# Deferring the routing-weight exponents and splitting the last low-part subtraction around the rank and dispatch steps

A Trainium2 kernel in raw Bass, reviewed for correctness before it was run.

## The reference

~~~python
import jax, jax.numpy as jnp
from jax import lax
import numpy as np
D_MODEL = 1024
BATCH = 1
SEQ = 128
DEPTH = 1
DEC_BATCH = 1
DEC_SEQ = 256
PAST_LEN = 128
GRID_W = 64
D_MIX = D_MODEL
D_RNN = D_MIX // 2
D_FOURIER = D_MIX - D_RNN
RNN_HEADS = 8
RNN_HEAD_DIM = D_RNN // RNN_HEADS
CONV_W = 4
CONV_LEFT = 2
RG_C = 8.0
FOURIER_GROUPS = 4
FOURIER_GROUP_DIM = D_FOURIER // FOURIER_GROUPS
D_IN = 2 * D_RNN + D_FOURIER
N_GROUPS = 4
EXPERTS_PER_GROUP = 4
N_EXPERTS = N_GROUPS * EXPERTS_PER_GROUP
TOP_K = 2
D_EXPERT = D_MODEL // 2
ALPHA = (2.0 * DEPTH) ** 0.25
BETA = (8.0 * DEPTH) ** -0.25
LN_EPS = 1e-5
N_MOD = 6
kernel_name = "hybrid_rglru_fnet_hmoe_flow_step"
def layer_norm(x, g, b):
    xf = x.astype(jnp.float32)
    mu = jnp.mean(xf, axis=-1, keepdims=True)
    var = jnp.mean(jnp.square(xf - mu), axis=-1, keepdims=True)
    y = (xf - mu) * lax.rsqrt(var + LN_EPS)
    return (y * g.astype(jnp.float32) + b.astype(jnp.float32)).astype(x.dtype)
def pos_embed_2d(n, d, dtype):
    rows = n // GRID_W
    r = jnp.repeat(jnp.arange(rows, dtype=jnp.float32), GRID_W)
    col = jnp.tile(jnp.arange(GRID_W, dtype=jnp.float32), rows)
    q = d // 4
    freqs = 1.0 / (10000.0 ** (jnp.arange(q, dtype=jnp.float32) / q))
    ar = r[:, None] * freqs[None]
    ac = col[:, None] * freqs[None]
    emb = jnp.concatenate([jnp.sin(ar), jnp.cos(ar), jnp.sin(ac), jnp.cos(ac)], axis=-1)
    return emb.astype(dtype)
def centred_conv(x, w, b):
    n = x.shape[1]
    xp = jnp.pad(x, ((0, 0), (CONV_LEFT, CONV_W - 1 - CONV_LEFT), (0, 0)))
    out = xp[:, 0:n] * w[0]
    for k in range(1, CONV_W):
        out = out + xp[:, k:k + n] * w[k]
    return out + b
def block_diag(x, w, b):
    bsz, n, _ = x.shape
    xh = x.reshape(bsz, n, RNN_HEADS, RNN_HEAD_DIM)
    y = jnp.einsum('bnhi,hij->bnhj', xh, w).reshape(bsz, n, D_RNN)
    return y + b
def _lin_combine(left, right):
    a1, b1 = left
    a2, b2 = right
    return a1 * a2, a2 * b1 + b2
def rglru_scan(x, wa, ba, wi, bi, lam, h0, reverse):
    xf = x.astype(jnp.float32)
    r = jax.nn.sigmoid(block_diag(x, wa, ba).astype(jnp.float32))
    i = jax.nn.sigmoid(block_diag(x, wi, bi).astype(jnp.float32))
    log_a = -RG_C * r * jax.nn.softplus(-lam.astype(jnp.float32))
    a = jnp.exp(log_a)
    mult = jnp.sqrt(-jnp.expm1(2.0 * log_a))
    bt = mult * i * xf
    h0f = h0.astype(jnp.float32)
    if reverse:
        bt = bt.at[:, -1].add(a[:, -1] * h0f)
    else:
        bt = bt.at[:, 0].add(a[:, 0] * h0f)
    _, h = lax.associative_scan(_lin_combine, (a, bt), axis=1, reverse=reverse)
    final = h[:, 0] if reverse else h[:, -1]
    return h.astype(x.dtype), final.astype(x.dtype)
def rglru_bidir(x, wa, ba, wi, bi, lam, h0):
    hf, sf = rglru_scan(x, wa[0], ba[0], wi[0], bi[0], lam[0], h0[:, 0], False)
    hb, sb = rglru_scan(x, wa[1], ba[1], wi[1], bi[1], lam[1], h0[:, 1], True)
    return hf + hb, jnp.stack([sf, sb], axis=1)
def fourier_mix(x, w, b):
    bsz, n, _ = x.shape
    xg = x.reshape(bsz, n, FOURIER_GROUPS, FOURIER_GROUP_DIM).astype(jnp.float32)
    f = jnp.fft.fft2(xg, axes=(1, 3), norm='ortho').real.astype(x.dtype)
    y = jnp.einsum('bngi,gij->bngj', f, w).reshape(bsz, n, D_FOURIER)
    return y + b
def hier_moe(h, wg, bg, we, be, w_gate, w_up, w_down):
    bsz, n, d = h.shape
    t = h.reshape(bsz * n, d)
    ntok = t.shape[0]
    pg = jax.nn.softmax((t @ wg + bg).astype(jnp.float32), axis=-1)
    g = jnp.argmax(pg, axis=-1)
    p_top = jnp.take_along_axis(pg, g[:, None], axis=-1)
    le = (t @ we + be).astype(jnp.float32).reshape(ntok, N_GROUPS, EXPERTS_PER_GROUP)
    le_g = jnp.take_along_axis(le, g[:, None, None], axis=1)[:, 0]
    pe = jax.nn.softmax(le_g, axis=-1)
    v, idx = lax.top_k(pe, TOP_K)
    v = v / jnp.sum(v, axis=-1, keepdims=True)
    w_k = p_top * v
    eidx = g[:, None] * EXPERTS_PER_GROUP + idx
    comb = jnp.sum(jax.nn.one_hot(eidx, N_EXPERTS, dtype=jnp.float32) * w_k[..., None], axis=1)
    hg = jnp.einsum('td,edf->tef', t, w_gate)
    hu = jnp.einsum('td,edf->tef', t, w_up)
    hid = jax.nn.silu(hg) * hu * comb[..., None].astype(t.dtype)
    out = jnp.einsum('tef,efd->td', hid, w_down)
    return out.reshape(bsz, n, d)
def trunk_layer(x, mod, h0, p):
    sh1, sc1, g1, sh2, sc2, g2 = [mod[:, k, None, :] for k in range(N_MOD)]
    h = x * (1.0 + sc1) + sh1
    u = h @ p['w_in']
    xr = u[..., :D_RNN]
    gr = u[..., D_RNN:2 * D_RNN]
    xf = u[..., 2 * D_RNN:]
    xr = centred_conv(xr, p['conv_w'], p['conv_b'])
    yr, states = rglru_bidir(xr, p['rg_wa'], p['rg_ba'], p['rg_wi'], p['rg_bi'], p['rg_lam'], h0)
    yr = yr * jax.nn.gelu(gr)
    yf = fourier_mix(xf, p['fn_w'], p['fn_b'])
    mix = jnp.concatenate([yr, yf], axis=-1) @ p['w_out']
    x = layer_norm(ALPHA * x + g1 * mix, p['ln1_g'], p['ln1_b'])
    h2 = x * (1.0 + sc2) + sh2
    y2 = hier_moe(h2, p['router_g_w'], p['router_g_b'], p['router_e_w'], p['router_e_b'],
                  p['ex_w_gate'], p['ex_w_up'], p['ex_w_down'])
    x = layer_norm(ALPHA * x + g2 * y2, p['ln2_g'], p['ln2_b'])
    return x, states
def setup_inputs(seed: int = 0) -> dict:
    key = jax.random.key(seed)
    ks = jax.random.split(key, 40)
    f32 = jnp.float32
    def nrm(k, shape, s):
        return jax.random.normal(k, shape, f32) * s
    lam_u = jax.random.uniform(ks[13], (DEPTH, 2, D_RNN), f32, 0.9, 0.999)
    return {
        'x_prompt': nrm(ks[0], (BATCH, SEQ, D_MODEL), 1.0),
        'x_sample': nrm(ks[1], (DEC_BATCH, DEC_SEQ, D_MODEL), 1.0),
        'state_rglru': nrm(ks[2], (DEC_BATCH, DEPTH, 2, D_RNN), 0.5),
        'c': nrm(ks[3], (DEC_BATCH, D_MODEL), 1.0),
        'c_ctx': nrm(ks[4], (D_MODEL,), 1.0),
        'ln_in_g': 1.0 + nrm(ks[5], (D_MODEL,), 0.02),
        'ln_in_b': nrm(ks[6], (D_MODEL,), 0.02),
        'w_ada': nrm(ks[7], (DEPTH, D_MODEL, N_MOD * D_MODEL), 0.5 * D_MODEL ** -0.5),
        'b_ada': nrm(ks[8], (DEPTH, N_MOD * D_MODEL), 0.02),
        'w_in': nrm(ks[9], (DEPTH, D_MODEL, D_IN), D_MODEL ** -0.5),
        'conv_w': nrm(ks[10], (DEPTH, CONV_W, D_RNN), CONV_W ** -0.5),
        'conv_b': nrm(ks[11], (DEPTH, D_RNN), 0.02),
        'rg_wa': nrm(ks[12], (DEPTH, 2, RNN_HEADS, RNN_HEAD_DIM, RNN_HEAD_DIM), RNN_HEAD_DIM ** -0.5),
        'rg_ba': nrm(ks[14], (DEPTH, 2, D_RNN), 0.02),
        'rg_wi': nrm(ks[15], (DEPTH, 2, RNN_HEADS, RNN_HEAD_DIM, RNN_HEAD_DIM), RNN_HEAD_DIM ** -0.5),
        'rg_bi': nrm(ks[16], (DEPTH, 2, D_RNN), 0.02),
        'rg_lam': jnp.log(lam_u) - jnp.log1p(-lam_u),
        'fn_w': nrm(ks[17], (DEPTH, FOURIER_GROUPS, FOURIER_GROUP_DIM, FOURIER_GROUP_DIM), FOURIER_GROUP_DIM ** -0.5),
        'fn_b': nrm(ks[18], (DEPTH, D_FOURIER), 0.02),
        'w_out': nrm(ks[19], (DEPTH, D_MIX, D_MODEL), BETA * D_MIX ** -0.5),
        'ln1_g': 1.0 + nrm(ks[20], (DEPTH, D_MODEL), 0.02),
        'ln1_b': nrm(ks[21], (DEPTH, D_MODEL), 0.02),
        'router_g_w': nrm(ks[22], (DEPTH, D_MODEL, N_GROUPS), D_MODEL ** -0.5),
        'router_g_b': nrm(ks[23], (DEPTH, N_GROUPS), 0.01),
        'router_e_w': nrm(ks[24], (DEPTH, D_MODEL, N_EXPERTS), D_MODEL ** -0.5),
        'router_e_b': nrm(ks[25], (DEPTH, N_EXPERTS), 0.01),
        'ex_w_gate': nrm(ks[26], (DEPTH, N_EXPERTS, D_MODEL, D_EXPERT), D_MODEL ** -0.5),
        'ex_w_up': nrm(ks[27], (DEPTH, N_EXPERTS, D_MODEL, D_EXPERT), D_MODEL ** -0.5),
        'ex_w_down': nrm(ks[28], (DEPTH, N_EXPERTS, D_EXPERT, D_MODEL), BETA * D_EXPERT ** -0.5),
        'ln2_g': 1.0 + nrm(ks[29], (DEPTH, D_MODEL), 0.02),
        'ln2_b': nrm(ks[30], (DEPTH, D_MODEL), 0.02),
    }
def reference(x_prompt, x_sample, state_rglru, c, c_ctx, ln_in_g, ln_in_b, w_ada, b_ada, w_in,
              conv_w, conv_b, rg_wa, rg_ba, rg_wi, rg_bi, rg_lam, fn_w, fn_b, w_out, ln1_g, ln1_b,
              router_g_w, router_g_b, router_e_w, router_e_b, ex_w_gate, ex_w_up, ex_w_down,
              ln2_g, ln2_b):
    n_lat = x_sample.shape[1]
    xp = layer_norm(x_prompt, ln_in_g, ln_in_b)
    xs = layer_norm(x_sample + pos_embed_2d(n_lat, D_MODEL, x_sample.dtype)[None], ln_in_g, ln_in_b)
    silu_c = jax.nn.silu(c)
    silu_ctx = jax.nn.silu(c_ctx)[None]
    new_states = []
    for l in range(DEPTH):
        p = {
            'w_in': w_in[l], 'conv_w': conv_w[l], 'conv_b': conv_b[l],
            'rg_wa': rg_wa[l], 'rg_ba': rg_ba[l], 'rg_wi': rg_wi[l], 'rg_bi': rg_bi[l], 'rg_lam': rg_lam[l],
            'fn_w': fn_w[l], 'fn_b': fn_b[l], 'w_out': w_out[l], 'ln1_g': ln1_g[l], 'ln1_b': ln1_b[l],
            'router_g_w': router_g_w[l], 'router_g_b': router_g_b[l],
            'router_e_w': router_e_w[l], 'router_e_b': router_e_b[l],
            'ex_w_gate': ex_w_gate[l], 'ex_w_up': ex_w_up[l], 'ex_w_down': ex_w_down[l],
            'ln2_g': ln2_g[l], 'ln2_b': ln2_b[l],
        }
        mod_ctx = (silu_ctx @ w_ada[l] + b_ada[l]).reshape(1, N_MOD, D_MODEL)
        mod_lat = (silu_c @ w_ada[l] + b_ada[l]).reshape(-1, N_MOD, D_MODEL)
        h0_ctx = jnp.zeros((xp.shape[0], 2, D_RNN), xp.dtype)
        xp, st_ctx = trunk_layer(xp, mod_ctx, h0_ctx, p)
        new_states.append(st_ctx)
        xs, _ = trunk_layer(xs, mod_lat, state_rglru[:, l], p)
    new_state_rglru = jnp.stack(new_states, axis=1)
    return (xp, xs, new_state_rglru)
_drawn_inputs = setup_inputs
def setup_inputs(seed=0):
    import zlib
    import numpy as np
    out = dict(_drawn_inputs(seed))
    spreads = {}
    factors = {'state_rglru': 6.233,
     'rg_ba': 8.0,
     'rg_bi': 6.576,
     'fn_b': 25.2,
     'ln1_g': 2.905,
     'ln1_b': 2.694,
     'router_g_b': 21.77,
     'router_e_b': 41.8,
     'ln2_g': 8.628,
     'ln2_b': 8.138}
    for name, (base, spread) in spreads.items():
        noise = np.random.default_rng([zlib.crc32(name.encode()), seed]).standard_normal(out[name].shape)
        drawn = base * np.exp(spread * noise) if base else spread * noise
        out[name] = __import__('jax').numpy.asarray(drawn.astype(out[name].dtype))
    for name, factor in factors.items():
        out[name] = (out[name] * factor).astype(out[name].dtype)
    return out
~~~

## The kernel before

This version passed the check below.

Parts that the change does not touch are left out, as marked.

~~~python
from contextlib import ExitStack
import numpy as np
import concourse.bass as bass
from concourse import mybir
F32 = mybir.dt.float32
F32R = mybir.dt.float32r
BF16 = mybir.dt.bfloat16
I32 = mybir.dt.int32
ALU = mybir.AluOpType
ACT = mybir.ActivationFunctionType
AX = mybir.AxisListType
P = 128
D = 1024
KD = D // P
SEQ = 128
LAT = 256
TOK = SEQ + LAT
NT = TOK // P
DR = D // 2
CR = DR // P
FG = 4
NE = 16
NG = 4
EPG = NE // NG
FE = D // 2
KF = FE // P
GRID_W = 64
ALPHA = 2.0 ** 0.25
LN_EPS = 1e-5
W = SEQ + 3 + LAT + 1
TC = [0, SEQ + 3, SEQ + 3 + P]
SEG = [(0, SEQ), (SEQ + 3, LAT)]
SEGC = [(0, SEQ), (SEQ, LAT)]
XW = W + 3
UNIT = 4096
RING = 6
SLOTS = 7
NP1 = 17
HALF = P // 2
CAP = P
PASSES = TOK // CAP
NSLOT = 2 * TOK
HS = NSLOT // 2
XCOL = NSLOT + CAP
NU = 3 * NE
LAST = NE - 1
G2_AT = NE - 3
WROW_AT = 4
C_ID = 0
C_BLK = 128
C_LG = C_BLK + 5 * 3 * 4
C_ROW = C_LG + NG + NE
C_SEG = C_ROW + 4
C_IOTA = C_SEG + 3 * NE
NCONST = C_IOTA + NSLOT
F_CH, F_CTX, F_LAT = 0, 256, 384
F_TRI = F_LAT + 2 * LAT
NDFT = F_TRI + 2 * P
A_C, A_CTX, A_BADA, A_LNG, A_LNB, A_CW, A_CB, A_L1G, A_L1B, NA = 0, 8, 16, 64, 72, 80, 96, 100, 108, 116
B_BA, B_BI, B_LAM, B_ST, B_FB, NB = 0, 8, 16, 24, 32, 36
SH1, SC1, G1, SH2, SC2, G2 = range(6)
def constants():
# ... lines 63 to 69 left out
    c[:, C_SEG:C_SEG + 3 * NE] = (np.arange(3 * NE) % NE != 0)
    for q in range(NG + NE):
        c[q::32, C_LG + q] = 1
    def dft(n):
# ... lines 74 to 86 left out
    k = np.tile(np.arange(GRID_W, dtype=np.float32), LAT // GRID_W)[:, None] * freqs[None]
    pos = np.concatenate([np.sin(r), np.cos(r), np.sin(k), np.cos(k)], axis=-1).astype(np.float32)
    return c, f, pos
def build(nc, t):
    ctx = ExitStack()
    with ctx:
        def sem(name):
            return ctx.enter_context(nc.semaphore(name))
# ... lines 95 to 97 left out
        RB = UNIT * 4
# ... lines 99 to 132 left out
        wr = keep("wr", [P, KD, 32])
        rb = keep("rb", [P, NG + NE])
        lg = keep("lg", [P, NT, NG + NE])
        router0 = place[0]
        rt = keep("rt", [P, 8, NT, NE])
        rs = keep("rs", [P, 12, NT])
        seltmp = at("seltmp", router0, [P, TOK])
        A0 = place[0]
        tts3 = at("tts3", A0 + 6144, [P, NT, D])
        tts = [tts3[:, i, :] for i in range(NT)]
        h2T = at("h2T", A0 + 18432, [P, KD, TOK])
        h2H = at("h2H", A0 + 30720, [P, NT, D], F32R)
        h2L = at("h2L", A0 + 43008, [P, NT, D], F32R)
        B0 = A0 + 39296
        rows0 = A0 + 55296
# ... lines 148 to 178 left out
        Z = at("Z", o, [P, 2, TOK]); o += 2 * TOK * 4
# ... lines 180 to 185 left out
        rows = at("rows", rows0, [P, 8, D])
        strow = at("strow", rows0 + 4 * D * 4, [P, P])
        o = A0
        gtmp = at("gtmp", o, [P, 3, 4, W])
# ... lines 190 to 201 left out
        PS = ctx.enter_context(nc.psum_tensor("PS", [P, 8, 512], F32))
        s = {n: sem(n) for n in (
# ... lines 204 to 207 left out
            "g1_out g1_in mod2_out sc2_in sh2_in "
            "x1_done h2_done mod2_done h2hi h2lo h2T_ps h2T_sb lg_ps assign_done rank_ps route_done "
            "pos_pool p1_used state_done st_ps st_row st_out tri_done dve_step act_step pool_step "
            "pw_done selA_done sel_done prow_ps prow_sb disp_ps disp_sb tail0 lgp_ps lgp_sb wr_zero io_done comb_done "
            "unit_used xs_ready sg_done silu_done hid_done ht_ps hts_done yh_done yl_done selA2 selT_done "
# ... lines 213 to 237 left out
        WIN_UNIT = [2, 5, 6]
        used_before = {RING: 1, RING + 1: 2, RING + 2: 5, RING + 3: 5}
        GATE_WITHIN = {5: 1, 6: 3, 10: 5, 11: 7}
        GATE_AFTER = {4: 0, 5: 2, 9: 4, 10: 6}
        ADA = [(SH1, 0), (SC1, 0), (SH1, 1), (SC1, 1), (G1, 0), (G1, 1), (SH2, 0), (SH2, 1), (SC2, 0), (SC2, 1),
               (G2, 0), (G2, 1)]
        ADA_GROUPS = [(0,), (1,), (2, 3), (4, 5), (6, 7, 8, 9), (10, 11)]
        ADA_BANK = [6, 6, 4, 5, 4, 3]
        GROUP_OF = {n: g for g, group in enumerate(ADA_GROUPS) for n in group}
        ADA_UNIT = [0, 1, 3, 4, 7, 8, 9, 10, 11, 12, 15, 16]
        ADA_COUNT = [1, 2, 3, 4, 8, 9, 10, 11, 12, 13, 16, 17]
# ... lines 249 to 280 left out
        COLS_BANK = [7, 0, 7, 7, 7, 7]
# ... lines 282 to 333 left out
        def _(act):
# ... lines 335 to 348 left out
            for q, c0 in enumerate((A_CTX, A_C)):
                act.activation(cond[:, :, q], cols[:, c0:c0 + KD], ACT.Exp, scale=-1.0).then_inc(s["cond_done"], 1)
            act.activation(spl[:, 0, :], cols[:, NA + B_LAM:NA + B_LAM + 8], ACT.Abs).then_inc(s["act_step"], 1)
            n_step[0] += 1
            act.wait_ge(s["act_step"], n_step[0])
            act.activation(spl[:, 1, :], spl[:, 0, :], ACT.Exp, scale=-1.0).then_inc(s["cond_done"], 1)
            def ada_rows(g):
                act.wait_ge(s["p1_used"], ADA_COUNT[ADA_GROUPS[g][-1]])
# ... lines 357 to 373 left out
            def gate(it):
# ... lines 375 to 388 left out
                act.activation(v_, tr, ACT.Tanh, bias=sc, scale=sc).then_inc(s["ta_done"], 1)
                act.activation(a_, tr, ACT.Exp, bias=sc, scale=sc).then_inc(s["ta_done"], 1)
                act.wait_ge(s["ta_done"], 2 * it + 2)
                act.activation(tr, a_, ACT.Square).then_inc(s["sq_done"], 1)
# ... lines 393 to 457 left out
            def h2_copies(i):
                act.wait_ge(s["h2T_ps"], i + 1)
                act.copy(h2T[:, :, i * P:(i + 1) * P], PS[:, 2 * i:2 * i + 2, :].rearrange("p a (k n) -> p (a k) n", n=P))\
                    .then_inc(s["h2T_sb"], 1)
            def h2_high(i):
                act.wait_ge(s["h2_done"], i + 1)
                if i == 0:
                    act.wait_ge(s["p1_used"], 15)
                act.copy(h2H[:, i, :], tts[i]).then_inc(s["h2hi"], 1)
            def logit_copies(i):
                act.wait_ge(s["lgp_ps"], i + 1)
                act.copy(mrow[:, i * P:(i + 1) * P], PS[:, 6 + i % 2, i * P:(i + 1) * P]).then_inc(s["lgp_sb"], 1)
            root(NT + 1)
            h2_copies(0)
            h2_copies(1)
            act.wait_ge(s["modT_ps"], 5)
            logit_copies(0)
            logit_copies(1)
            root(NT + 2)
            h2_high(0)
            h2_high(1)
            h2_copies(2)
            logit_copies(2)
            h2_high(2)
            act.wait_ge(s["lg_ps"], 1)
            ada_rows(5)
            act.wait_ge(s["assign_done"], 2)
            act.activation(rt[:, 6, :, 0:NG], rt[:, 5, :, 0:NG], ACT.Exp).then_inc(s["pos_pool"], 1)
            act.activation(rs[:, 5, :], rs[:, 4, :], ACT.Exp).then_inc(s["pos_pool"], 1)
            counts = {}
            def x_in(e):
                n = counts[e] = tokens_of(act, e)
                off = act.value_load(cnt[0:1, 1 + NE + e:2 + NE + e], min_val=0, max_val=NSLOT)
                dst = xs[e % 2]
                if e == 0:
                    act.wait_ge(s["disp_sb"], KD)
                    act.wait_ge(s["sel_done"], 2 * NT)
                    act.wait_ge(s["tail0"], 1)
                if e == 1:
                    act.wait_ge(s["disp_sb"], 2 * KD)
                if e >= 2:
                    used(act, unit(e - 2, 1))
                def few():
                    act.copy(dst[:, 0:KD // 2, 0:HALF], xTa[:, :, bass.ds(off, HALF)])
                    act.copy(dst[:, KD // 2:, 0:HALF], xTb[:, :, bass.ds(off, HALF)]).then_inc(s["xs_ready"], 1)
                def many():
                    act.copy(dst[:, 0:KD // 2, :], xTa[:, :, bass.ds(off, CAP)])
                    act.copy(dst[:, KD // 2:, :], xTb[:, :, bass.ds(off, CAP)]).then_inc(s["xs_ready"], 1)
                fork(act, n, few, many)
            def x_out(n):
                h, k = n // KD, n % KD
                act.wait_ge(s["disp_ps"], n + 1)
                dst = (xTa if k < KD // 2 else xTb)[:, k % (KD // 2), h * HS:(h + 1) * HS]
                act.copy(dst, PS[:, 4 + n % 4, 0:HS]).then_inc(s["disp_sb"], 1)
            act.wait_ge(s["route_done"], 1)
            for n in range(KD):
                if n == 0:
                    act.wait_ge(s["h2lo"], NT)
                    act.wait_ge(s["lg_ps"], 1)
                x_out(n)
            act.wait_ge(s["prow_ps"], 1)
            act.copy(Prow[:, :, :], PS[:, 2:4, 0:TOK]).then_inc(s["prow_sb"], 1)
            for n in range(KD, 2 * KD):
                if n == KD + 1:
                    x_in(0)
                x_out(n)
            def gate_tanh(e):
                used(act, unit(e, 0))
                need(act, "hid_done", e)
                fork(act, counts[e],
                     lambda: act.activation(sg[:, 0:FE // 2], PS[:, 0, 0:FE // 2], ACT.Tanh, scale=0.5)
                     .then_inc(s["sg_done"], 1),
                     lambda: act.activation(sg[:, :], PS[:, 0, :], ACT.Tanh, scale=0.5).then_inc(s["sg_done"], 1))
            def hid_out(e):
                act.wait_ge(s["ht_ps"], e + 1)
                if e:
                    used(act, unit(e - 1, 2))
                fork(act, counts[e],
                     lambda: act.copy(hTs[:, 0:2, :], PS[:, 2, 0:2 * P].rearrange("p (c n) -> p c n", n=P))
                     .then_inc(s["hts_done"], 1),
                     lambda: act.copy(hTs[:, :, :], PS[:, 2, :].rearrange("p (c n) -> p c n", n=P))
                     .then_inc(s["hts_done"], 1))
            def y_out(e):
                used(act, unit(e, 2))
                if e < LAST:
                    need(act, "c_ps", NT * e)
                need(act, "yl_done", e)
                if e == 0:
                    act.wait_ge(s["disp_sb"], 2 * KD)
# ... lines 547 to 617 left out
        def _(dve):
            n_step = [0]
            n_norm = [0]
            def step(ins):
                n_step[0] += 1
                ins.then_inc(s["dve_step"], 1)
            def link(ins):
                step(ins)
                dve.wait_ge(s["dve_step"], n_step[0])
            def norm_var(x, st):
                step(dve.bn_stats(st[:, 0:6], x[:, 0:512]))
                link(dve.bn_stats(st[:, 6:12], x[:, 512:1024]))
                link(dve.bn_aggr(st[:, 12:14], st[:, 0:12].rearrange("p (a b) -> p a b", b=6)))
# ... lines 631 to 641 left out
            def token_norm(i):
                norm_root(stat[:, i, :])
                dve.tensor_scalar(xn[:, i, :], xn[:, i, :], stat[:, i, 12:13], stat[:, i, 13:14],
                                  ALU.subtract, ALU.mult).then_inc(s["ln_xhat"], 1)
            token_var(0)
            token_norm(0)
# ... lines 648 to 678 left out
            def mod_out(n):
# ... lines 680 to 682 left out
                if m == 0:
                    dve.wait_ge(s["modT_ps"], g + 1)
                    need(dve, "mod_sb", n)
                    link(dve.tensor_reduce(msum[:, :, 0:size],
                                           PS[:, COLS_BANK[g], :].rearrange("p (q j r) -> p q r j", j=4, r=32)[:, :, 0:size, :],
                                           AX.X, ALU.add))
                dve.tensor_tensor(modT[:, c0:c0 + 4, :], msum[:, :, 2 * m:2 * m + 2],
                                  cols[:, A_BADA + c0:A_BADA + c0 + 4].unsqueeze(2).broadcast_to([P, 4, 2]),
# ... lines 691 to 727 left out
            def folds():
# ... lines 729 to 731 left out
                for n, (c0, m) in enumerate(SEG):
                    o, h = (0, P)[n], m // 2
                    a_, b_ = xf[:, :, c0 + 1:c0 + h], xf[:, :, c0 + m - 1:c0 + h:-1]
                    step(dve.tensor_tensor(fold[:, :, o + 1:o + h], a_, b_, ALU.add))
                    step(dve.tensor_tensor(fold[:, :, o + h + 1:o + m], a_, b_, ALU.subtract))
                    step(dve.tensor_copy(fold[:, :, o:o + 1], xf[:, :, c0:c0 + 1]))
                    step(dve.tensor_copy(nyq[:, :, n * HALF:n * HALF + 1], xf[:, :, c0 + h:c0 + h + 1]))
                    step(dve.memset(fold[:, :, o + h:o + h + 1], 0.0))
                dve.wait_ge(s["dve_step"], n_step[0])
                dve.nop().then_inc(s["fold_done"], 1)
# ... lines 742 to 751 left out
            for b in range(2):
# ... lines 753 to 768 left out
                for it in range(4 * b, 4 * b + 4):
                    c, d = it // 2, it % 2
                    for n, (c0, m) in enumerate(SEG):
# ... lines 772 to 776 left out
                        if n == 0:
                            step(sc_)
                    sc_.then_inc(s["scan_done"], 1)
                    dve.wait_ge(s["scan_done"], it + 1)
# ... lines 781 to 792 left out
            for c in range(CR):
                link(dve.scalar_tensor_tensor(out=gr[:, c, :], in0=xf[:, c, :], scalar=1.0, in1=gr[:, c, :],
                                              op0=ALU.add, op1=ALU.mult))
                for (c0, m), (k0, _) in zip(SEG, SEGC):
                    step(dve.scalar_tensor_tensor(out=mixT[:, c, k0:k0 + m], in0=xc[:, c, c0:c0 + m],
                                                  scalar=0.5, in1=gr[:, c, c0:c0 + m], op0=ALU.mult, op1=ALU.mult))
                dve.wait_ge(s["dve_step"], n_step[0])
# ... lines 800 to 815 left out
            for i in range(NT):
                link(dve.tensor_tensor(xn[:, i, :], xn[:, i, :], lnin[:, 0, :], ALU.mult))
                step(dve.tensor_tensor(xn[:, i, :], xn[:, i, :], lnin[:, 1, :], ALU.add))
            dve.wait_ge(s["g1_in"], 16)
            dve.wait_ge(s["dve_step"], n_step[0])
            def low_part(i):
                dve.wait_ge(s["h2hi"], i + 1)
                dve.wait_ge(s["h2_done"], i + 1)
                dve.tensor_tensor(h2L[:, i, :], tts[i], h2H[:, i, :].bitcast(F32), ALU.subtract).then_inc(s["h2lo"], 1)
            for i in range(NT):
                x, m = xn[:, i, :], tts[i]
                mixed = PS[:, 2 * i:2 * i + 2, :].rearrange("p a n -> p (a n)")
                if i < NT - 1:
# ... lines 829 to 832 left out
                else:
                    for h in range(2):
                        to = slice(512 * h, 512 * (h + 1))
                        dve.wait_ge(s["p1_used"], 14 + h)
                        link(dve.tensor_tensor(m[:, to], mixed[:, to], rows[:, 1, to], ALU.mult))
                        link(dve.scalar_tensor_tensor(out=x[:, to], in0=x[:, to], scalar=ALPHA, in1=m[:, to],
                                                      op0=ALU.mult, op1=ALU.add))
                        link(dve.bn_stats(stat[:, i, 6 * h:6 * h + 6], x[:, to]))
                    link(dve.bn_aggr(stat[:, i, 12:14], stat[:, i, 0:12].rearrange("p (a b) -> p a b", b=6)))
                    dve.tensor_scalar(stat[:, i, 13:14], stat[:, i, 13:14], LN_EPS, None, ALU.add)\
                        .then_inc(s["var_done"], 1)
                q = 1 if i else 0
                if i == 0:
                    dve.wait_ge(s["sc2_in"], 16)
                    dve.wait_ge(s["sh2_in"], 16)
                step(dve.scalar_tensor_tensor(out=m, in0=x, scalar=stat[:, i, 12:13], in1=rows[:, 2 + q, :],
                                              op0=ALU.subtract, op1=ALU.mult))
                norm_root(stat[:, i, :])
                dve.scalar_tensor_tensor(out=m, in0=m, scalar=stat[:, i, 13:14], in1=rows[:, 4 + q, :],
                                         op0=ALU.mult, op1=ALU.add).then_inc(s["h2_done"], 1)
                dve.tensor_scalar(x, x, stat[:, i, 12:13], stat[:, i, 13:14], ALU.subtract, ALU.mult)\
                    .then_inc(s["x1n"], 1)
            low_part(0)
            low_part(1)
            dve.wait_ge(s["lg_ps"], 1)
            dve.wait_ge(s["rtr_in"], 64)
            link(dve.tensor_tensor(lg[:, :, :], PS[:, 0, 0:NT * 20].rearrange("p (i n) -> p i n", n=20),
                                   rb[:, :].unsqueeze(1).broadcast_to([P, NT, 20]), ALU.add))
            def wide(v, n):
                return v.unsqueeze(2).broadcast_to([P, NT, n])
            NB5 = NT * 5
            free_wr = wr[:, :, :].rearrange("p k n -> p (k n)")
            first, seen, rest, second = (free_wr[:, 60 * q:60 * (q + 1)] for q in range(4))
            mx1, mx2 = free_wr[:, 240:240 + NB5], rt[:, 7].rearrange("p i e -> p (i e)")[:, 0:NB5]
            def fours(v):
                return v.rearrange("p (b e) -> p b e", e=EPG)
            def first_max(x, mx, oh):
                link(dve.tensor_reduce(mx, fours(x), AX.X, ALU.max))
                link(dve.tensor_tensor(fours(oh), fours(x), mx.unsqueeze(2).broadcast_to([P, NB5, EPG]), ALU.is_equal))
                link(dve.tensor_tensor_scan(seen, cst[:, C_BLK:C_LG], oh, 0.0, ALU.mult, ALU.add))
                link(dve.scalar_tensor_tensor(out=oh, in0=seen, scalar=1.0, in1=oh, op0=ALU.is_equal, op1=ALU.mult))
            lgs = lg[:, :, :].rearrange("p i n -> p (i n)")
            first_max(lgs, mx1, first)
            link(dve.scalar_tensor_tensor(out=rest, in0=first, scalar=-2e30, in1=lgs, op0=ALU.mult, op1=ALU.add))
            first_max(rest, mx2, second)
            def blocks(v):
                return v.rearrange("p (i g e) -> p i g e", g=5, e=EPG)
            def by_group(v):
                return v.rearrange("p i (g e) -> p i g e", e=EPG)
            og = blocks(first)[:, :, 0, :]
            chosen = og.unsqueeze(3).broadcast_to([P, NT, NG, EPG])
            oh1, oh2, both = rt[:, 1], rt[:, 2], rt[:, 4]
            link(dve.tensor_tensor(rt[:, 0].rearrange("p i e -> p (i e)").rearrange("p (i g e) -> p i g e", g=NG, e=EPG),
                                   blocks(first)[:, :, 1:, :], blocks(second)[:, :, 1:, :], ALU.add))
            step(dve.tensor_tensor(by_group(marks16[:, :, :]), by_group(rt[:, 0]), chosen, ALU.mult))
            link(dve.tensor_tensor(by_group(both), by_group(rt[:, 0]), chosen, ALU.mult))
            link(dve.tensor_tensor_scan(rt[:, 3].rearrange("p i e -> p (i e)"), cst[:, C_SEG:C_SEG + NT * NE],
                                        both.rearrange("p i e -> p (i e)"), 0.0, ALU.mult, ALU.add))
            dve.tensor_tensor(before16[:, :, :], rt[:, 3], both, ALU.subtract).then_inc(s["assign_done"], 1)
            step(dve.tensor_tensor(by_group(oh1), blocks(first)[:, :, 1:, :], chosen, ALU.mult))
            step(dve.tensor_tensor(by_group(oh2), blocks(second)[:, :, 1:, :], chosen, ALU.mult))
            m5 = mx1.rearrange("p (i g) -> p i g", g=5)
            step(dve.tensor_tensor(rt[:, 5, :, 0:NG], lg[:, :, 0:NG], wide(m5[:, :, 0], NG), ALU.subtract))
            link(dve.tensor_tensor(mx2, mx2, mx1, ALU.subtract))
            link(dve.tensor_tensor(rt[:, 5, :, NG:2 * NG], mx2.rearrange("p (i g) -> p i g", g=5)[:, :, 1:], og, ALU.mult))
            dve.tensor_reduce(rs[:, 4, :], rt[:, 5, :, NG:2 * NG], AX.X, ALU.add).then_inc(s["assign_done"], 1)
            dve.wait_ge(s["st_ps"], 1)
            dve.tensor_copy(strow[0:8, :], PS[0:8, 2, 128:256]).then_inc(s["st_row"], 1)
            low_part(2)
            dve.wait_ge(s["rank_ps"], 1)
            place_ps = PS[:, 1, 0:NT * NE].rearrange("p (i e) -> p i e", e=NE)
            step(dve.tensor_tensor(rt[:, 3], place_ps, oh1, ALU.mult))
            step(dve.tensor_tensor(rt[:, 4], place_ps, oh2, ALU.mult))
            step(dve.tensor_copy(totoff[:, :, :], PS[:, 1, NT * NE:(NT + 2) * NE].rearrange("p (a e) -> p a e", e=NE)))
            dve.wait_ge(s["dve_step"], n_step[0] - 1)
            step(dve.tensor_reduce(pw[:, 0, :], rt[:, 3], AX.X, ALU.add))
            step(dve.tensor_reduce(pw[:, 1, :], rt[:, 4], AX.X, ALU.add))
            dve.wait_ge(s["dve_step"], n_step[0])
            dve.nop().then_inc(s["pw_done"], 1)
            def pick(m):
                h, i = m // NT, m % NT
                need(dve, "sel_done", m - 1)
                dve.tensor_scalar(selA[:, m % 2, :], cst[:, C_IOTA + h * HS:C_IOTA + (h + 1) * HS], pw[:, 0, i:i + 1],
                                  None, ALU.is_equal).then_inc(s["selA_done"], 1)
            def pick2(m):
                h, i = m // NT, m % NT
                dve.wait_ge(s["selA_done"], m + 1)
                if m == 0:
                    dve.wait_ge(s["h2lo"], NT)
                    dve.wait_ge(s["h2T_ps"], NT)
                dve.scalar_tensor_tensor(out=sel[:, i, h * HS:(h + 1) * HS], in0=cst[:, C_IOTA + h * HS:C_IOTA + (h + 1) * HS],
                                         scalar=pw[:, 1, i:i + 1], in1=selA[:, m % 2, :], op0=ALU.is_equal, op1=ALU.add)\
                    .then_inc(s["sel_done"], 1)
            dve.wait_ge(s["iota_in"], 16)
            pick(0)
            for m in range(1, 2 * NT):
                pick(m)
                pick2(m - 1)
                if m == NT:
                    for n in range(10, 12):
                        mod_out(n)
            pick2(2 * NT - 1)
            tot, off = totoff[:, 0, :], totoff[:, 1, :]
            link(dve.tensor_reduce(small[:, 0:1], tot, AX.X, ALU.max))
            step(dve.tensor_copy(cnt[:, 0:1], small[:, 0:1]))
            step(dve.tensor_copy(cnt[:, 1:1 + NE], tot))
            for pb in range(PASSES):
                step(dve.tensor_scalar(cnt[:, 1 + NE + pb * NE:1 + NE + (pb + 1) * NE], off, float(pb * CAP),
                                       float(NSLOT), ALU.add, ALU.min))
            dve.wait_ge(s["dve_step"], n_step[0])
            dve.nop().then_inc(s["route_done"], 1)
            for q in range(1 + PASSES):
                row = cst[:, C_ROW + q:C_ROW + q + 1]
                link(dve.tensor_scalar(io[:, q, :], off, row, 1.0, ALU.add, ALU.add))
                link(dve.scalar_tensor_tensor(out=io[:, q, :], in0=tot, scalar=row, in1=io[:, q, :], op0=ALU.is_gt,
                                              op1=ALU.mult))
                dve.tensor_scalar(io[:, q, :], io[:, q, :], -1.0, None, ALU.add).then_inc(s["io_done"], 1)
            dve.wait_ge(s["pos_pool"], 2)
            link(dve.tensor_reduce(rs[:, 6, :], rt[:, 6, :, 0:NG], AX.X, ALU.add))
            link(dve.tensor_scalar(rs[:, 7, :], rs[:, 5, :], 1.0, None, ALU.add))
            link(dve.tensor_tensor(rs[:, 6, :], rs[:, 6, :], rs[:, 7, :], ALU.mult))
            link(dve.reciprocal(wk[:, 0, :], rs[:, 6, :]))
            link(dve.tensor_tensor(wk[:, 1, :], wk[:, 0, :], rs[:, 5, :], ALU.mult))
            step(dve.tensor_tensor(rt[:, 3], oh1, wide(wk[:, 0, :], NE), ALU.mult))
            link(dve.tensor_tensor(rt[:, 4], oh2, wide(wk[:, 1, :], NE), ALU.mult))
            dve.tensor_tensor(comb[:, :, :], rt[:, 3], rt[:, 4], ALU.add).then_inc(s["comb_done"], 1)
            counts = {}
            def silu(e):
                counts[e] = tokens_of(dve, e)
                dve.wait_ge(s["sg_done"], e + 1)
                fork(dve, counts[e],
                     lambda: dve.scalar_tensor_tensor(out=sg[:, 0:FE // 2], in0=sg[:, 0:FE // 2], scalar=1.0,
                                                      in1=PS[:, 0, 0:FE // 2], op0=ALU.add, op1=ALU.mult)
                     .then_inc(s["silu_done"], 1),
                     lambda: dve.scalar_tensor_tensor(out=sg[:, :], in0=sg[:, :], scalar=1.0, in1=PS[:, 0, :],
                                                      op0=ALU.add, op1=ALU.mult).then_inc(s["silu_done"], 1))
            def hidden(e):
                used(dve, unit(e, 1))
# ... lines 971 to 1005 left out
            def y_low(e):
# ... lines 1007 to 1009 left out
                if e >= LAST - 1:
                    w = wl[:, e % 2:e % 2 + 1]
                    fork(dve, counts[e],
                         lambda: dve.scalar_tensor_tensor(out=low[:, 0:512], in0=PS[:, yb, :], scalar=w,
                                                          in1=high[:, 0:512].bitcast(F32), op0=ALU.mult,
                                                          op1=ALU.subtract).then_inc(s["yl_done"], 1),
                         lambda: dve.scalar_tensor_tensor(out=low[:, :], in0=PS[:, yb:yb + 2, :].rearrange("p a n -> p (a n)"),
                                                          scalar=w, in1=high[:, :].bitcast(F32), op0=ALU.mult,
                                                          op1=ALU.subtract).then_inc(s["yl_done"], 1))
                    return
                fork(dve, counts[e],
                     lambda: dve.tensor_tensor(low[:, 0:512], PS[:, 3, :], high[:, 0:512].bitcast(F32), ALU.subtract)
                     .then_inc(s["yl_done"], 1),
                     lambda: dve.tensor_tensor(low[:, :], PS[:, 3:5, :].rearrange("p a n -> p (a n)"),
                                               high[:, :].bitcast(F32), ALU.subtract).then_inc(s["yl_done"], 1))
            def gather(e, i):
                dve.wait_ge(s["c_ps"], NT * e + i + 1)
# ... lines 1027 to 1060 left out
            def again(k, pb, e):
# ... lines 1062 to 1074 left out
                dve.tensor_tensor(yl[:, :], PS[:, 3:5, :].rearrange("p a n -> p (a n)"),
                                  yh[:, :].bitcast(F32), ALU.subtract).then_inc(s["ov_yl"], 1)
                for i in range(NT):
                    dve.wait_ge(s["ov_c"], k * NT + i + 1)
# ... lines 1079 to 1084 left out
            def spread(i):
                st, m = stat[:, i, :], y12[:, i, :]
                step(dve.scalar_tensor_tensor(out=m, in0=m, scalar=st[:, 12:13], in1=ln2[:, 0, :],
                                              op0=ALU.subtract, op1=ALU.mult))
                norm_root(st)
                dve.scalar_tensor_tensor(out=m, in0=m, scalar=st[:, 13:14], in1=ln2[:, 1, :],
# ... lines 1091 to 1099 left out
            def settle(i):
                st, m = stat[:, i, :], y12[:, i, :]
                step(dve.scalar_tensor_tensor(out=m, in0=m, scalar=st[:, 1:2], in1=ln2[:, 0, :],
                                              op0=ALU.add, op1=ALU.mult))
                norm_root(st)
# ... lines 1105 to 1127 left out
        def _(pool):
            n_step = [0]
            def link(ins):
                n_step[0] += 1
                ins.then_inc(s["pool_step"], 1)
                pool.wait_ge(s["pool_step"], n_step[0])
            pool.memset(wbd[:, :, :], 0.0).then_inc(s["zeroed"], 1)
            pool.memset(cond32[:, :, :], 0.0).then_inc(s["zeroed"], 1)
            pool.memset(xpad[:, :, 0:2], 0.0)
            pool.memset(xpad[:, :, 2 + W:XW], 0.0)
            pool.memset(hT[:, :, SEQ:SEQ + 3], 0.0)
            pool.memset(hT[:, :, W - 1:W], 0.0).then_inc(s["zeroed"], 1)
            pool.memset(nyq[:, :, :], 0.0).then_inc(s["zeroed"], 1)
            def q_item(it):
                pool.wait_ge(s["gate_act"], it + 1)
                g = gtmp[:, 1, it % 4]
                link(pool.tensor_scalar(g, g, 1.0, None, ALU.add))
                pool.tensor_tensor(g, g, xc[:, it // 2, :], ALU.mult).then_inc(s["q_done"], 1)
            pool.wait_ge(s["conv_done"], CR)
            for it in range(8):
                q_item(it)
            pool.memset(wr[:, :, NG + NE:], 0.0).then_inc(s["wr_zero"], 1)
            pool.dma_start(wr[:, :, 0:NG], t["router_g_w"][0].rearrange("(k p) n -> p k n", p=P)).then_inc(s["rtr_in"], 16)
            pool.dma_start(wr[:, :, NG:NG + NE], t["router_e_w"][0].rearrange("(k p) n -> p k n", p=P)).then_inc(s["rtr_in"], 16)
            pool.dma_start(rb[:, 0:NG], t["router_g_b"].partition_broadcast(P)).then_inc(s["rtr_in"], 16)
            pool.dma_start(rb[:, NG:], t["router_e_b"].partition_broadcast(P)).then_inc(s["rtr_in"], 16)
            pool.wait_ge(s["st_row"], 1)
            pool.dma_start(t["new_state"], strow[0:2 * CR, :]).then_inc(s["st_out"], 16)
            pool.wait_ge(s["st_out"], 16)
            pool.wait_ge(s["lg_ps"], 1)
            pool.wait_ge(s["h2lo"], NT)
            pool.memset(xTa[:, :, NSLOT:], 0.0)
            pool.memset(xTb[:, :, NSLOT:], 0.0).then_inc(s["tail0"], 1)
            pool.wait_ge(s["sel_done"], 2 * NT)
            pool.wait_ge(s["ln1_in"], 32)
            for i in range(NT):
                pool.wait_ge(s["x1n"], i + 1)
                link(pool.tensor_tensor(xn[:, i, :], xn[:, i, :], rows[:, 6, :], ALU.mult))
                pool.tensor_tensor(xn[:, i, :], xn[:, i, :], rows[:, 7, :], ALU.add).then_inc(s["x1_done"], 1)
        @block.tensor
        def _(pe):
            ident = cst[:, C_ID:C_ID + P]
            pe.wait_ge(s["const_in"], 16)
            pe.wait_ge(s["rowA_in"], 16)
            pe.transpose(PS[:, 0, 0:NA], rowA[0:NA, :], cst[0:NA, C_ID:C_ID + NA])
            pe.wait_ge(s["rowB_in"], 16)
            pe.transpose(PS[:, 0, NA:NA + NB], rowB[0:NB, :], cst[0:NB, C_ID:C_ID + NB]).then_inc(s["cols_ps"], 1)
            def ada_sums(n, u):
                p1_loaded(pe, u)
                w = unit3(ring[(u + 1) % RING])
                g = GROUP_OF[n]
                first, last, m = ADA_GROUPS[g][0], ADA_GROUPS[g][-1], n - ADA_GROUPS[g][0]
                if n == 2:
                    pe.wait_ge(s["xT_sb"], 6)
                if n == first:
                    need(pe, "mrow_sb", g)
                for k in range(KD):
# ... lines 1185 to 1327 left out
            def h2_cols(i):
                pe.wait_ge(s["h2_done"], i + 1)
                for k in range(KD):
                    mm = pe.transpose(PS[:, 2 * i + k // 4, (k % 4) * P:(k % 4 + 1) * P], tts[i][:, k * P:(k + 1) * P], ident)
                mm.then_inc(s["h2T_ps"], 1)
            def logit_parts(i):
# ... lines 1334 to 1355 left out
            pe.wait_ge(s["state_done"], 8)
            pe.transpose(PS[0:8, 2, 128:256], stin[:, 0:8], ident).then_inc(s["st_ps"], 1)
            ada_sums(10, 15)
            pe.wait_ge(s["tri_done"], 1)
            pe.wait_ge(s["assign_done"], 1)
            for i in range(NT + 2):
                for j in range(min(i, NT - 1) + 1):
                    mm = pe.matmul(PS[:, 1, NE * i:NE * (i + 1)], tri_ones[:, 0 if j == i else 1, :],
                                   (before16 if i == NT + 1 else marks16)[:, j, :],
                                   start=(j == 0), stop=(i >= NT and j == NT - 1))
                if i < NT:
                    for j in range(NT):
                        mm = pe.matmul(PS[:, 1, NE * i:NE * (i + 1)], tri_ones[:, 1, :], before16[:, j, :],
                                       start=False, stop=(j == NT - 1))
            mm.then_inc(s["rank_ps"], 1)
            ada_sums(11, 16)
            def dispatch(n):
                h, k = n // KD, n % KD
                if n >= 4:
                    pe.wait_ge(s["disp_sb"], n - 3)
                for i in range(NT):
                    if k == 0:
                        pe.wait_ge(s["sel_done"], h * NT + i + 1)
                    for part in (h2H, h2L):
                        mm = pe.matmul(PS[:, 4 + n % 4, 0:HS], part[:, i, k * P:(k + 1) * P],
                                       sel[:, i, h * HS:(h + 1) * HS], start=(i == 0 and part is h2H),
                                       stop=(i == NT - 1 and part is h2L))
                mm.then_inc(s["disp_ps"], 1)
            pe.wait_ge(s["h2hi"], NT)
            pe.wait_ge(s["h2lo"], NT)
            for n in range(KD):
                if n == 1:
                    ada_cols(5)
                if n == 3:
                    pe.wait_ge(s["mod_sb"], 12)
                dispatch(n)
            pe.wait_ge(s["pw_done"], 1)
            pe.wait_ge(s["st_row"], 1)
            for q in range(2):
                for i in range(NT):
                    mm = pe.matmul(PS[:, 2 + q, i * P:(i + 1) * P], pw[:, q, i:i + 1].broadcast_to([P, P]), ident,
                                   start=True, stop=True)
            mm.then_inc(s["prow_ps"], 1)
            for n in range(KD, 2 * KD):
                dispatch(n)
            counts = {}
            def project_in(e, j):
                v = unit(e, j)
                if j == 0:
                    counts[e] = tokens_of(pe, e)
                    need(pe, "silu_done", e)
                    pe.wait_ge(s["xs_ready"], e + 1)
                else:
                    need(pe, "hid_done", e)
                loaded(pe, v)
                w, x = weights(v), xs[e % 2]
                def few():
                    for k in range(KD):
                        for h in range(2):
                            mm = pe.matmul(PS[HALF * h:HALF * (h + 1), j, 0:FE // 2], x[:, k, 0:HALF],
                                           w[:, k, h * (FE // 2):(h + 1) * (FE // 2)], start=(k == 0), stop=(k == KD - 1))
                    mm.then_inc(s["unit_used"], 1)
# ... lines 1418 to 1573 left out
_INS = ["x_prompt", "x_sample", "w_ada", "w_in", "rg_wa", "rg_wi", "fn_w", "w_out", "router_g_w", "router_e_w",
        "router_g_b", "router_e_b", "ex_w_gate", "ex_w_up", "ex_w_down", "ln1_g", "ln1_b", "ln2_g", "ln2_b"]
_COLS_A = ["c", "c_ctx", "b_ada", "ln_in_g", "ln_in_b", "conv_w", "conv_b", "ln1_g", "ln1_b"]
_COLS_B = ["rg_ba", "rg_bi", "rg_lam", "state_rglru", "fn_b"]
def kernel(**inputs):
# ... lines 1579 to 1591 left out
    t = {n: nc.dram_tensor("in_" + n, a.shape, mybir.dt.from_np(a.dtype), kind="ExternalInput").ap()
         for n, a in arrays.items()}
    outs = {"y_prompt": (1, SEQ, D), "y_sample": (1, LAT, D), "new_state": (8, P)}
    for n, shape in outs.items():
        t[n] = nc.dram_tensor("out_" + n, shape, F32, kind="ExternalOutput").ap()
    t["row_scratch"] = nc.dram_tensor("row_scratch", (6, D), F32, kind="Internal").ap()
# ... lines 1598 to 1601 left out
~~~

## The change

The change shortens the Vector-engine path from the router's assignment to the first dispatch matmuls. The work that only feeds the combine weights moves into `exponents()` after `route_done`, and the two Scalar-engine `Exp` calls move behind the copy of `Prow`. The residual `h2L` of the last token tile is produced in two 512-column halves. The first comes before the rank product; the second, with the state-row copy, comes after the first three selection blocks, and the waits on `h2lo` are raised to match.

~~~diff
--- before.py
+++ after.py
@@ -480,11 +480,8 @@
             logit_copies(2)
             h2_high(2)
             act.wait_ge(s["lg_ps"], 1)
             ada_rows(5)
-            act.wait_ge(s["assign_done"], 2)
-            act.activation(rt[:, 6, :, 0:NG], rt[:, 5, :, 0:NG], ACT.Exp).then_inc(s["pos_pool"], 1)
-            act.activation(rs[:, 5, :], rs[:, 4, :], ACT.Exp).then_inc(s["pos_pool"], 1)
             counts = {}
             def x_in(e):
                 n = counts[e] = tokens_of(act, e)
                 off = act.value_load(cnt[0:1, 1 + NE + e:2 + NE + e], min_val=0, max_val=NSLOT)
@@ -511,13 +508,16 @@
                 act.copy(dst, PS[:, 4 + n % 4, 0:HS]).then_inc(s["disp_sb"], 1)
             act.wait_ge(s["route_done"], 1)
             for n in range(KD):
                 if n == 0:
-                    act.wait_ge(s["h2lo"], NT)
+                    act.wait_ge(s["h2lo"], NT + 1)
                     act.wait_ge(s["lg_ps"], 1)
                 x_out(n)
             act.wait_ge(s["prow_ps"], 1)
             act.copy(Prow[:, :, :], PS[:, 2:4, 0:TOK]).then_inc(s["prow_sb"], 1)
+            act.wait_ge(s["assign_done"], 2)
+            act.activation(rt[:, 6, :, 0:NG], rt[:, 5, :, 0:NG], ACT.Exp).then_inc(s["pos_pool"], 1)
+            act.activation(rs[:, 5, :], rs[:, 4, :], ACT.Exp).then_inc(s["pos_pool"], 1)
             for n in range(KD, 2 * KD):
                 if n == KD + 1:
                     x_in(0)
                 x_out(n)
@@ -890,16 +890,21 @@
                                         both.rearrange("p i e -> p (i e)"), 0.0, ALU.mult, ALU.add))
             dve.tensor_tensor(before16[:, :, :], rt[:, 3], both, ALU.subtract).then_inc(s["assign_done"], 1)
             step(dve.tensor_tensor(by_group(oh1), blocks(first)[:, :, 1:, :], chosen, ALU.mult))
             step(dve.tensor_tensor(by_group(oh2), blocks(second)[:, :, 1:, :], chosen, ALU.mult))
-            m5 = mx1.rearrange("p (i g) -> p i g", g=5)
-            step(dve.tensor_tensor(rt[:, 5, :, 0:NG], lg[:, :, 0:NG], wide(m5[:, :, 0], NG), ALU.subtract))
-            link(dve.tensor_tensor(mx2, mx2, mx1, ALU.subtract))
-            link(dve.tensor_tensor(rt[:, 5, :, NG:2 * NG], mx2.rearrange("p (i g) -> p i g", g=5)[:, :, 1:], og, ALU.mult))
-            dve.tensor_reduce(rs[:, 4, :], rt[:, 5, :, NG:2 * NG], AX.X, ALU.add).then_inc(s["assign_done"], 1)
-            dve.wait_ge(s["st_ps"], 1)
-            dve.tensor_copy(strow[0:8, :], PS[0:8, 2, 128:256]).then_inc(s["st_row"], 1)
-            low_part(2)
+            def low_half(h):
+                to = slice(512 * h, 512 * (h + 1))
+                dve.wait_ge(s["h2hi"], NT)
+                dve.tensor_tensor(h2L[:, NT - 1, to], tts[NT - 1][:, to], h2H[:, NT - 1, to].bitcast(F32), ALU.subtract)\
+                    .then_inc(s["h2lo"], 1)
+            def exponents():
+                m5 = mx1.rearrange("p (i g) -> p i g", g=5)
+                step(dve.tensor_tensor(rt[:, 5, :, 0:NG], lg[:, :, 0:NG], wide(m5[:, :, 0], NG), ALU.subtract))
+                link(dve.tensor_tensor(mx2, mx2, mx1, ALU.subtract))
+                link(dve.tensor_tensor(rt[:, 5, :, NG:2 * NG], mx2.rearrange("p (i g) -> p i g", g=5)[:, :, 1:], og,
+                                       ALU.mult))
+                dve.tensor_reduce(rs[:, 4, :], rt[:, 5, :, NG:2 * NG], AX.X, ALU.add).then_inc(s["assign_done"], 1)
+            low_half(0)
             dve.wait_ge(s["rank_ps"], 1)
             place_ps = PS[:, 1, 0:NT * NE].rearrange("p (i e) -> p i e", e=NE)
             step(dve.tensor_tensor(rt[:, 3], place_ps, oh1, ALU.mult))
             step(dve.tensor_tensor(rt[:, 4], place_ps, oh2, ALU.mult))
@@ -928,8 +933,11 @@
             for m in range(1, 2 * NT):
                 pick(m)
                 pick2(m - 1)
                 if m == NT:
+                    low_half(1)
+                    dve.wait_ge(s["st_ps"], 1)
+                    dve.tensor_copy(strow[0:8, :], PS[0:8, 2, 128:256]).then_inc(s["st_row"], 1)
                     for n in range(10, 12):
                         mod_out(n)
             pick2(2 * NT - 1)
             tot, off = totoff[:, 0, :], totoff[:, 1, :]
@@ -940,8 +948,9 @@
                 step(dve.tensor_scalar(cnt[:, 1 + NE + pb * NE:1 + NE + (pb + 1) * NE], off, float(pb * CAP),
                                        float(NSLOT), ALU.add, ALU.min))
             dve.wait_ge(s["dve_step"], n_step[0])
             dve.nop().then_inc(s["route_done"], 1)
+            exponents()
             for q in range(1 + PASSES):
                 row = cst[:, C_ROW + q:C_ROW + q + 1]
                 link(dve.tensor_scalar(io[:, q, :], off, row, 1.0, ALU.add, ALU.add))
                 link(dve.scalar_tensor_tensor(out=io[:, q, :], in0=tot, scalar=row, in1=io[:, q, :], op0=ALU.is_gt,
@@ -1154,9 +1163,9 @@
             pool.wait_ge(s["st_row"], 1)
             pool.dma_start(t["new_state"], strow[0:2 * CR, :]).then_inc(s["st_out"], 16)
             pool.wait_ge(s["st_out"], 16)
             pool.wait_ge(s["lg_ps"], 1)
-            pool.wait_ge(s["h2lo"], NT)
+            pool.wait_ge(s["h2lo"], NT + 1)
             pool.memset(xTa[:, :, NSLOT:], 0.0)
             pool.memset(xTb[:, :, NSLOT:], 0.0).then_inc(s["tail0"], 1)
             pool.wait_ge(s["sel_done"], 2 * NT)
             pool.wait_ge(s["ln1_in"], 32)
@@ -1387,8 +1396,10 @@
                 if n == 1:
                     ada_cols(5)
                 if n == 3:
                     pe.wait_ge(s["mod_sb"], 12)
+                if n == KD // 2:
+                    pe.wait_ge(s["h2lo"], NT + 1)
                 dispatch(n)
             pe.wait_ge(s["pw_done"], 1)
             pe.wait_ge(s["st_row"], 1)
             for q in range(2):
~~~

## The check

The check is the build for the chip, then a run in the instruction-level simulator with its race detector on. The run must end, and the outputs must be finite and agree with the reference within bounds. The ways it can end:

A. it passes
B. a data race: two accesses to the same memory (SBUF, PSUM or DRAM) that nothing orders, a PSUM bank conflict among them
C. a semaphore race: a wait that different increments can meet, or an increment or clear that is not ordered with a wait and can change what the wait sees
D. deadlock or hang: instructions wait on each other for ever, whether the build finds the cycle, the simulator stops, or the run times out
E. NaN or inf turns up in an output or on the way
F. wrong values: finite, but they differ from the reference by more than the check allows
G. a read of memory that was never written or still holds another tile's data, or an access out of bounds
H. the build refuses the kernel: no space, an operand or instruction that the hardware rules do not allow, or a check of the builder such as low-precision accumulation
I. the chip stops the program with an error

## The review, before the run

**`h2lo` counts.** `low_part(0)`, `low_part(1)`, `low_half(0)` and `low_half(1)` give 1 to 4, all from the Vector engine in order. Dispatch n = 0..3 reads `h2L[:, 2, 0:512]` behind `h2lo >= 3`. At `n == KD // 2` the tensor engine waits for 4 before it reads columns 512 and up. The two halves are disjoint, so writing the second during dispatch 0..3 is safe. Dropping the `h2_done` wait is safe too: `h2hi >= 3` comes from `h2_high(2)`, which itself waited for `h2_done`.

**Overlays.** `pick2(0)` still waits for `h2lo >= NT`, so `sel` may be written before `low_half(1)` reads `tts[2][:, 512:]`, at A0+16384 to A0+18432. The address of `sel` is not shown. The `lg_ps` waits before the `xTa`/`xTb` writes suggest that one of these 14336-byte buffers lies over `h2T` and below `h2H` at A0+30720. If `sel` lies before that buffer, it ends by A0+16384 and is clear. This is plausible but not proved. The Act and Pool waits rose to 4, which fits an overlap of that buffer with the second half.

**Deadlock.** `low_half(1)` and `st_row` come before `mod_out(10)` and need nothing from dispatch 4 or later. `mod_out` needs `ada_cols(5)`, issued at n = 1. Act starts `x_out` after `route_done`. `exponents()` follows `route_done` with no wait on another engine, so `assign_done` reaches 2. The Vector engine's `pos_pool` wait is met after `Prow`, which needs only `pw_done`, `st_row` and dispatch 0..7. There is no cycle.

**PSUM.** Bank 2 holds the state transpose longer. Rank uses bank 1, `ada_sums(11, 16)` bank 3 and dispatch banks 4..7. The `prow` matmuls wait for `st_row`. Safe.

**Late inputs of `exponents()`.** `mx1`, `first`, `mx2` in `rt[7]` and `lg` are not rewritten in the visible code in between. Its inner `link` calls are kept.

**Same-engine ordering around the moved block.** This deserves the least trust. `oh1` and `oh2` are written by

`step(dve.tensor_tensor(by_group(oh1), ...))` and `step(dve.tensor_tensor(by_group(oh2), ...))`.

`step` only increments `dve_step`; it does not wait. Before the change, `link(dve.tensor_tensor(mx2, mx2, mx1, ...))` followed, and its `wait_ge(s["dve_step"], n_step[0])` covered both writes. That link has moved behind `route_done`.

Now the next instructions are `low_half(0)`, the wait for `rank_ps`, and then `step(dve.tensor_tensor(rt[:, 3], place_ps, oh1, ALU.mult))` and its twin with `oh2`. No `dve_step` wait lies between. The next one, `n_step[0] - 1`, comes after both reads.

The other waits do not cover the writes:
- `h2hi` comes from Act's copy of `tts[2]`, which needs only `h2_done`.
- `rank_ps` follows from `assign_done >= 1`, which is raised by the `before16` subtraction, issued before `oh1` and `oh2`.
- `low_half(0)` increments `h2lo`, which this engine first waits for in `pick2(0)`, after the reads.

The `rank_ps` chain does order the overwriting of `rt[3]` and `rt[4]` after `before16` read them. It does not order `oh1` and `oh2`.

The Trainium skill's VectorE page says that the drain does not make a same-engine read after write safe without a semaphore. It also says one intervening Vector operation removed the effect on silicon, so `low_half(0)` may hide it there. A detector that works from semaphores would not count that. The kernel's own habit, with `link` on dependent steps and self-waits in `pick` and `pick2`, points to a detector that checks same-engine pairs.

**Numerics.** The arithmetic is unchanged.

Chances: A 10, B 80, C 1, D 2, E 1, F 3, G 1, H 1, I 1.

Forecast: B.

## The result

The version failed with a data race.

~~~text
RaceCondition: Single-core race (core 0)
READ(rt_83) without proper synchronization with prior op WRITE(rt_83) which is DVE instruction #253, but this READ is only synchronized with DVE instructions through #252.
Prior Instruction I-2227 : DVE TensorTensor out=[dt.float32@rt_83_set+48:[[384, 128], [1, 48]]] in=[dt.float32@wr_80_set+4:[[256, 128], [20, 3], [1, 16]], dt.float32@wr_80_set:[[256, 128], [20, 3], [1, 4], [0, 4]]] op=AluOpType.mult  update:S[dve_step]++1
Current Instruction I-2232 : DVE TensorTensor wait:S[rank_ps]>=1 out=[dt.float32@rt_83_set+144:[[384, 128], [1, 48]]] in=[dt.float32@PS_set+512:[[4096, 128], [1, 48]], dt.float32@rt_83_set+48:[[384, 128], [1, 48]]] op=AluOpType.mult  update:S[dve_step]++1
~~~

## The repair

A later version passed the same check. Against the failing version:

~~~diff
--- before.py
+++ after.py
@@ -899,18 +899,19 @@
             def exponents():
                 m5 = mx1.rearrange("p (i g) -> p i g", g=5)
                 step(dve.tensor_tensor(rt[:, 5, :, 0:NG], lg[:, :, 0:NG], wide(m5[:, :, 0], NG), ALU.subtract))
                 link(dve.tensor_tensor(mx2, mx2, mx1, ALU.subtract))
                 link(dve.tensor_tensor(rt[:, 5, :, NG:2 * NG], mx2.rearrange("p (i g) -> p i g", g=5)[:, :, 1:], og,
                                        ALU.mult))
                 dve.tensor_reduce(rs[:, 4, :], rt[:, 5, :, NG:2 * NG], AX.X, ALU.add).then_inc(s["assign_done"], 1)
             low_half(0)
             dve.wait_ge(s["rank_ps"], 1)
+            dve.wait_ge(s["dve_step"], n_step[0])
             place_ps = PS[:, 1, 0:NT * NE].rearrange("p (i e) -> p i e", e=NE)
             step(dve.tensor_tensor(rt[:, 3], place_ps, oh1, ALU.mult))
             step(dve.tensor_tensor(rt[:, 4], place_ps, oh2, ALU.mult))
             step(dve.tensor_copy(totoff[:, :, :], PS[:, 1, NT * NE:(NT + 2) * NE].rearrange("p (a e) -> p a e", e=NE)))
             dve.wait_ge(s["dve_step"], n_step[0] - 1)
             step(dve.tensor_reduce(pw[:, 0, :], rt[:, 3], AX.X, ALU.add))
             step(dve.tensor_reduce(pw[:, 1, :], rt[:, 4], AX.X, ALU.add))
             dve.wait_ge(s["dve_step"], n_step[0])
             dve.nop().then_inc(s["pw_done"], 1)
~~~

## Why

The message names two Vector-engine instructions.

The prior one, I-2227, writes `rt_83_set+48` from `wr_80_set+4` and `wr_80_set`. `rt` has 8 planes of NT × NE = 3 × 16 = 48 elements, so offset 48 is `rt[:, 1]`, which is `oh1`. The writer is `step(dve.tensor_tensor(by_group(oh1), blocks(first)[:, :, 1:, :], chosen, ALU.mult))`.

The current one, I-2232, reads `PS_set+512` (bank 1) and `rt_83_set+48`, and writes offset 144 = 3 × 48. It is `step(dve.tensor_tensor(rt[:, 3], place_ps, oh1, ALU.mult))`.

`step` increments `dve_step` and waits for nothing. In the passing version the first four `dve_step` increments after `before16` were `oh1`, `oh2`, the `rt[:, 5]` subtraction and `mx2`. The fourth was a `link`, whose `dve.wait_ge(s["dve_step"], n_step[0])` covered all four. A fifth, the product with `og`, was a `link` too. The wait after `mx2` already ordered the two one-hot planes before the rank products, although its evident purpose was the read of `mx2` that follows.

The change moved the `rt[:, 5]` and `mx2` instructions into `exponents()`, after `route_done`. Both `link` calls went with them. Between the `oh1` write and its read there remain the `oh2` write, `low_half(0)` with its `h2hi` wait, and the `rank_ps` wait.

The `rank_ps` wait explains the tool's "only synchronized with DVE instructions through #252". The rank matmuls start after `assign_done` reaches 1. That increment belongs to the `before16` subtraction, the Vector instruction just before the `oh1` write. So #252 reads as `before16` and #253 as `oh1`. The number 252 is tied to `before16` by this code order, not by a line of tool text. The `h2hi` wait adds nothing, because the Scalar engine's copy depends on `h2_done`, which is older.

`oh2` has the same hole. It is written by `step` and read by `step(dve.tensor_tensor(rt[:, 4], place_ps, oh2, ALU.mult))` before the next `dve_step` wait. The tool stopped at `oh1`, so no run shows a report for `oh2`.

The repair is one added line, `dve.wait_ge(s["dve_step"], n_step[0])`, placed after the `rank_ps` wait. `low_half(0)` does not call `step`, so `n_step[0]` there is the count after the `oh2` write. `dve_step` reaches it only when both one-hot writes have completed. The wait therefore orders both reads and does not merely satisfy the detector.

It cannot block for ever: its increments come from instructions this engine issued earlier, and none of those waits on anything later.

The later `dve.wait_ge(s["dve_step"], n_step[0] - 1)` is too late to help, since both reads precede it.

The rest of the change has no part in the fault: the split of `low_part(2)`, the waits raised to `NT + 1`, the later `st_row` copy, and the moved `Exp` calls. Those lines stand unchanged in the version that passed. The address of `sel`, and so whether it could overlap the second half of `tts[2]`, is still not shown, but that run reported nothing there.

## On a chip

The Trainium skill's VectorE page states that the drain does not make a same-engine read after write safe without a semaphore, so the missing order is a real hazard in principle. The same page reports that one intervening Vector instruction removed the measured effect, and here at least one (`low_half(0)`) stands between each write and its read, with the `rank_ps` wait as well. Stale one-hot values are therefore unlikely on a chip but not excluded; no chip run is shown.

## The review in hindsight

The review was right in letter and in place. The deciding step was to ask which wait used to cover `oh1` and `oh2`. It found the `link` on `mx2` and saw that it "has moved behind `route_done`".

It then closed the other candidates one by one. `h2hi` rests on `h2_done`, `rank_ps` rests on the `before16` increment issued before the two writes, and `h2lo` is not waited for until `pick2(0)`. The tool's "through #252" agrees with the account of `rank_ps`.

That the detector checks same-engine pairs was inferred from the kernel's habit of self-waits, and the message confirms it. The review left the address of `sel` open and said so, which the printed code did not allow it to settle.

## What to carry to other kernels

When a block is moved, list the waits inside it as well as its reads and writes. A self-wait on the current value of a step count covers every earlier instruction that increments that count, including writes that have nothing to do with the moved block. For each un-waited write just above the gap, find the first reader below it and name the wait that now orders the two. A wait on another engine's semaphore covers this engine's own instructions at most up to the latest of their increments that the other engine had waited for, directly or through a third engine, and that may be one instruction too early.
